# A change to a kernel

A Trainium2 kernel in raw Bass. Each change is traced through the code before it is run; then its result is given, and at the end why.

## The inputs

From the reference program:

~~~python
D_MODEL = 2048
BATCH = 1
SEQ = 256
DEPTH = 1
CHUNK = 64
Q_BLOCK = 128
ATTN_WIDTH = D_MODEL // 2
SSM_WIDTH = D_MODEL - ATTN_WIDTH
N_HEADS = 8
HEAD_DIM = ATTN_WIDTH // (2 * N_HEADS)
V_DIM = 2 * HEAD_DIM
ROT_DIM = HEAD_DIM // 4
ROPE_THETA = 500000.0
SSM_GROUP = 16
N_SSM_GROUPS = SSM_WIDTH // SSM_GROUP
SSM_STATE = 64
D_FF = 256 * ((8 * D_MODEL // 3 + 255) // 256)
IN_COLS = 3 * ATTN_WIDTH + SSM_WIDTH
N_MOD = 9
EPS = 1e-6
NEG_INF = -1e30
kernel_name = "hymba_diffattn_s5_macaron_block"
~~~

The reference program's inputs, by name, type and shape:

~~~text
x: float32 [1, 256, 2048]
c: float32 [1, 2048]
positions: int32 [1, 256]
w_ada: float32 [1, 2048, 18432]
b_ada: float32 [1, 18432]
ffn1_norm: float32 [1, 2048]
ffn1_w1: float32 [1, 2048, 5632]
ffn1_w3: float32 [1, 2048, 5632]
ffn1_w2: float32 [1, 5632, 2048]
mix_norm: float32 [1, 2048]
w_in: float32 [1, 2048, 4096]
q_norm: float32 [1, 64]
k_norm: float32 [1, 64]
lambda_q1: float32 [1, 64]
lambda_k1: float32 [1, 64]
lambda_q2: float32 [1, 64]
lambda_k2: float32 [1, 64]
attn_subln: float32 [1, 128]
ssm_a_re: float32 [1, 64, 64]
ssm_a_im: float32 [1, 64, 64]
ssm_log_dt: float32 [1, 64]
ssm_b_re: float32 [1, 64, 64, 16]
ssm_b_im: float32 [1, 64, 64, 16]
ssm_c_re: float32 [1, 64, 16, 64]
ssm_c_im: float32 [1, 64, 16, 64]
ssm_d: float32 [1, 64, 16]
w_glu: float32 [1, 1024, 1024]
b_glu: float32 [1, 1024]
ssm_out_norm: float32 [1, 1024]
w_out: float32 [1, 2048, 2048]
ffn2_norm: float32 [1, 2048]
ffn2_w1: float32 [1, 2048, 5632]
ffn2_w3: float32 [1, 2048, 5632]
ffn2_w2: float32 [1, 5632, 2048]
~~~

## The kernel

This version passes the check below. Parts that the changes do not touch are left out, as marked.

~~~python
from contextlib import ExitStack
import numpy as np
import concourse.bass as bass
from concourse import mybir
F32 = mybir.dt.float32
F32R = mybir.dt.float32r
I32 = mybir.dt.int32
ACT = mybir.ActivationFunctionType
ALU = mybir.AluOpType
AX = mybir.AxisListType
P = 128
D = 2048
T = 256
TT = T // P
KD = D // P
# ... lines 16 to 20 left out
HEADS = 8
# ... lines 22 to 29 left out
ADA_FIRST = 8
# ... lines 31 to 43 left out
Q_GLU = Q_WIN + 32
Q_OUT = Q_GLU + 4
Q_FFN2 = Q_OUT + 16
# ... lines 47 to 49 left out
J_GLU = J_WIN + 4
J_OUT = J_GLU + 1
J_FFN2 = J_OUT + 4
T_H1 = 0
T_FFN1 = 8
T_H2 = T_FFN1 + 2 * sum(THIRDS)
# ... lines 56 to 66 stand in the diff
XA_OUT = 24
XA_FFN2 = XA_OUT + 16
SSM_RD = 2
# ... lines 70 to 79 stand in the diff
          ssm_c_im, ssm_d, w_glu, b_glu, ssm_out_norm, w_out,
          ffn2_norm, ffn2_w1, ffn2_w3, ffn2_w2, out):
    ctx = ExitStack()
    with ctx:
        def sb(name, shape, dt=F32):
            return ctx.enter_context(nc.sbuf_tensor(name, [P] + shape, dt))
        def overlay(first, *specs):
            with ExitStack() as s:
                if first:
                    s.enter_context(nc.sbuf_tensor(f"skip_{specs[0][0]}", [P, first // 4], F32))
                return [s.enter_context(nc.sbuf_tensor(n, [P] + shape, dt)) for n, shape, dt in specs]
        def sem(name):
            return ctx.enter_context(nc.semaphore(name))
        X = sb("X", [TT, D])
# ... lines 94 to 102 left out
        iota_t = sb("iota_t", [T])
        cols = sb("cols", [328])
# ... lines 105 to 115 left out
        ssq = sb("ssq", [TT])
        rstd = sb("rstd", [TT])
        diag = sb("diag", [NB])
        small = sb("small", [112])
        rope_g = sb("rope_g", [2, 4, TT, 8])
        gain_col = sb("gain_col", [2])
        cs_pos = sb("cs_pos", [2, TT, 8])
        early_mask = diag[:].rearrange("p (t k) -> p t k", t=TT)
        (qt,) = overlay(0, ("qt", [8, T], F32))
        (qk_ss,) = overlay(8 * 1024, ("qk_ss", [64], F32))
        (kt,) = overlay(16 * 1024, ("kt", [8, T], F32))
        h_hi = sb("h_hi", [KD, T], F32R)
        h_lo = sb("h_lo", [KD, T], F32R)
        K = 1024
        gt_hi, gt_lo, s1, g, ada, acc, gate = overlay(
            0, ("gt_hi", [16, T], F32R), ("gt_lo", [16, T], F32R), ("s1", [TT, NB], F32),
            ("g", [TT, NB], F32), ("ada", [2, 4, NB], F32), ("acc", [2, 2, NB], F32), ("gate", [D], F32))
        (xs,) = overlay(0, ("xs", [TT, D], F32))
# ... lines 134 to 137 left out
        v_tok, ao, u_tok, q_tok, k_tok, ut = overlay(
            0, ("v_tok", [TT, AW], F32), ("ao", [TT, AW], F32), ("u_tok", [TT, SW], F32),
            ("q_tok", [TT, AW], F32), ("k_tok", [TT, AW], F32), ("ut", [8, T], F32))
        dskip, p1, p2 = overlay(8 * K, ("dskip", [SW], F32), ("p1", [2, T], F32), ("p2", [2, T], F32))
        late_cs, late_zin = overlay(8 * K, ("late_cs", [2, T], F32), ("late_zin", [2, T], F32))
        kp0, xx0, yy0, nf, ab, cs3, zin0, zz, back = overlay(
            48 * K, ("kp0", [T], F32), ("xx0", [T], F32), ("yy0", [T], F32),
            ("nf", [2, T], F32), ("ab", [T], F32), ("cs3", [3, 2, T], F32), ("zin0", [2, T], F32),
            ("zz", [2, T], F32), ("back", [2, 2, 2, T], F32))
        posi, posr, lamv, posf, chunk_c, chunk_r, ang, qkn = overlay(
            12 * K, ("posi", [TT], I32), ("posr", [T], I32), ("lamv", [4, HD], F32), ("posf", [TT], F32),
            ("chunk_c", [TT], F32), ("chunk_r", [T], F32), ("ang", [4, TT, 8], F32), ("qkn", [2, HD], F32))
        (yy1,) = overlay(2 * K, ("yy1", [T], F32))
# ... lines 151 to 157 left out
        (y_sq,) = overlay(40 * K, ("y_sq", [TT, SW], F32))
        ev_tmp, gsig0, mask, rope_t, bglu_b = overlay(
            48 * K, ("ev_tmp", [2, NB], F32), ("gsig0", [TT, NB], F32), ("mask", [TT, T], F32),
            ("rope_t", [4, P], F32), ("bglu_b", [SW], F32))
        (gsig1,) = overlay(40 * K, ("gsig1", [TT, NB], F32))
        gsig = [gsig0, gsig1]
        sm, pr, aw, at = overlay(
            24 * K, ("sm", [2, 2, T], F32), ("pr", [2, 2, T], F32), ("aw", [2, T], F32), ("at", [2, T], F32))
# ... lines 166 to 170 left out
        tr = ps("tr", 2)
# ... lines 172 to 178 left out
        job_read = [sem("job_a_read"), sem("job_b_read")]
# ... lines 180 to 184 left out
        tr_written = sem("tr_written")
        tr_hi = sem("tr_hi")
        tr_free = sem("tr_free")
# ... lines 188 to 201 left out
        ssum = sem("ssum")
        xs_ready = sem("xs_ready")
# ... lines 204 to 226 left out
        sq_read = sem("sq_read")
        qk_ready = sem("qk_ready")
        sc_half = sem("sc_half")
        sc_ready = sem("sc_ready")
        sc_read = sem("sc_read")
# ... lines 232 to 237 stand in the diff
        ang_ready = sem("ang_ready")
        trig_ready = sem("trig_ready")
        lam_in = sem("lam_in")
        lam_ex = sem("lam_ex")
        ao_ready = sem("ao_ready")
# ... lines 243 to 245 left out
        y2_ready = sem("y2_ready")
        C_ARE, C_AIM, C_LDT = 0, 32, 64
        C_COND, C_N1, C_N2, C_N3, C_OUTN, C_SUBLN = 96, 112, 128, 144, 160, 168
# ... lines 249 to 253 left out
        win_v, glu_v, wout_v = wv(w_in), wv(w_glu), wv(w_out)
# ... lines 255 to 257 left out
        def cols512(v, k, n):
            return v[:, 4 * k:4 * k + 4, bass.ds(n * NB, NB)]
# ... lines 260 to 285 left out
        def ada_done_up(layer, t, s, i):
# ... lines 287 to 292 left out
            elif s == late and layer == 1:
                return [(ADA_UP1[t], i, 1)]
            elif s == late and t == 0:
                return [(ADA_UP2, i, 0)]
            return []
        def ada_done_down(layer, t, s):
            if layer == 1 and t == 0 and s == 0:
                return [(ADA_UP1[0] + 2 * THIRDS[0] - 1, 0, 1)]
            if layer == 1 and s in (4, 8, min(12, 4 * THIRDS[t] - 1)):
                m = (s + 1) // 4 - 1
                return [(ADA_DOWN1[t] + m, 0, m % 2)]
# ... lines 304 to 310 stand in the diff
        def tile_steps(s):
            if s < FIRST_STEP:
                return []
            return range((s - FIRST_STEP) * NT // (32 - FIRST_STEP), (s + 1 - FIRST_STEP) * NT // (32 - FIRST_STEP))
        block = ctx.enter_context(nc.Block())
        @block.sync
        def _(sp):
            def load_quad(q, di, src):
                if q >= 4 or not isinstance(di, int):
                    sp.wait_ge(split, q - 3 + di)
                elif q == 0:
                    sp.wait_ge(ada_pe, ADA_FIRST)
                else:
                    sp.wait_ge(ada_fma, 12 * ADA_FIRST - 12 + 4 * q)
                sp.dma_start(raw[:, q % 4], src).then_inc(raw_landed[q % 4], 16)
            def load_ada(b, db, k):
                if 4 * b + k >= 4 * ADA_FIRST + 2 or not isinstance(db, int):
                    sp.wait_ge(ada_fma, 4 * (4 * b + k) - 4 - ADA_PE_FMA + 16 * db)
                sp.dma_start(ada[:, k % 2], cols512(ada_v, k, b + db)).then_inc(ada_landed[k % 2], 16)
            def load_first_ada(b):
                for k in range(4):
# ... lines 332 to 336 left out
                    sp.dma_start(raw[:, k], cols512(ada_v, k, b)).then_inc(raw_landed[k], 16)
# ... lines 338 to 342 left out
            sp.dma_start(small[64:96, 24:26], ssm_log_dt[0].rearrange("(r g) -> r g", g=2)).then_inc(small_in, 16)
# ... lines 344 to 360 left out
            def ffn(layer, q0, j0, t0, w1, w3, w2):
                for t, (blk, n, qu, qd, _, _) in enumerate(thirds(q0, j0, t0)):
                    def up(i):
                        def quads(ss):
                            for s in ss:
                                load_quad(qu + s, 8 * i, cols512((w1, w3)[s // 4], s % 4, blk + i))
# ... lines 367 to 382 left out
                    for s in range(4 * n):
                        load_quad(qd + s, 0, cols512(w2[:, 4 * blk:4 * (blk + n)], s % n, s // n))
# ... lines 385 to 388 left out
            for s in range(32):
                load_quad(Q_WIN + s, 0, cols512(win_v, s % 4, WIN_JOBS[s // 4]))
                if s == 4:
                    sp.wait_ge(tr_free, T_H2 + 8)
# ... lines 393 to 403 left out
                    sp.dma_start(posi[:], positions.rearrange("a (t p) -> p (a t)", p=P),
                                 allow_slow_non_contiguous=True).then_inc(mix2_in, 16)
                    sp.dma_start(posr[:], positions.to_broadcast([P, T])).then_inc(mix2_in, 16)
            for s in range(4):
                load_quad(Q_GLU + s, 0, cols512(glu_v, s % 2, s // 2))
# ... lines 409 to 415 stand in the diff
                sp.dma_start(out_v[:, :, n * NB:(n + 1) * NB], X[:, :, n * NB:(n + 1) * NB]).then_inc(out_done, 16)
            sp.wait_ge(out_done, 64)
        @block.scalar
        def _(act):
            def round_quad(q, di):
                act.wait_ge(raw_landed[q % 4], 16 * (ADA_FIRST + q // 4 + 1) + 4 * di)
                if q >= 2 or not isinstance(di, int):
                    act.wait_ge(quads_used, q - 1 + di)
                nc.scalar.activation(w_hi[:, q % 2], raw[:, q % 4], ACT.Copy).then_inc(rounded, 1)
            def save_mod(b, db):
                act.wait_ge(cols_reduced, b + db + 1)
                bank = b % 2 if isinstance(db, int) and b < ADA_FIRST else 0
                nc.scalar.activation(mod[:, bass.ds(4 * b + 4 * db, 4)], misc[:, bank, 0:4], ACT.Copy)\
                    .then_inc(mod_saved, 1)
            def h_norm(base, x_ready_n):
                if x_ready_n:
                    act.wait_ge(x_added, x_ready_n)
                else:
                    act.wait_ge(x_in, 16)
                for t in range(TT):
                    nc.scalar.activation(xs[:, t], X[:, t], ACT.Square, accum_out=ssq[:, t:t + 1]).then_inc(ssum, 1)
            def hi_scaled(bank, m, hi, k0, scale, bias):
                act.wait_ge(tr_written, bank + 1)
                for kk in range(2):
                    k = 2 * m + kk
                    last = nc.scalar.activation(hi[:, k0 + k], tr[:, bank % 2, kk * T:(kk + 1) * T], ACT.Identity,
                                                bias=bias(k), scale=scale(k))
                last.then_inc(tr_hi, 1)
            def hi_plain(bank, dst):
                act.wait_ge(tr_written, bank + 1)
                nc.scalar.activation(dst, tr[:, bank % 2], ACT.Copy).then_inc(tr_hi, 1)
            def h_make(sub, bank0, q0):
                act.wait_ge(coef, sub + 1)
                for m in range(8):
                    if m in QUADS_IN_H[sub]:
                        round_quad(q0 + QUADS_IN_H[sub][m], 0)
                    hi_scaled(bank0 + m, m, h_hi, 0, lambda k: h_scale[:, k:k + 1], lambda k: h_shift[:, k:k + 1])
                round_quad(q0 + 3, 0)
            def hi_gt(bank, dk, b):
                act.wait_ge(tr_written, bank[0] + b + 1 + bank[1])
                nc.scalar.activation(gt_hi[:, bass.ds(4 * dk + 2 * b, 2)].rearrange("p k t -> p (k t)"),
                                     tr[:, b], ACT.Copy).then_inc(tr_hi, 1)
            def save_gate(gg, n):
                act.wait_ge(gate_bcast, gg + 1)
                nc.scalar.activation(gate[:, n * NB:(n + 1) * NB], misc[:, 1], ACT.Copy).then_inc(gate_saved, 1)
            def ffn(layer, q0, j0, t0):
                for t, (blk, n, qu, qd, jp, tb) in enumerate(thirds(q0, j0, t0)):
                    def silu(i):
                        act.wait_ge(quads_used, qu + 4 + 8 * i)
                        if jp or not isinstance(i, int):
                            act.wait_ge(job_read[1], jp + i)
                        nc.scalar.activation(s1[:], acc_a[:], ACT.Silu).then_inc(job_read[0], 1)
                    def up(i):
                        peeled = isinstance(i, int)
                        for s in range(8):
                            if not (t == 0 and peeled and s < 4):
                                round_quad(qu + s, 8 * i)
# ... lines 473 to 480 left out
                    for s in range(4 * n):
                        round_quad(qd + s, 0)
# ... lines 483 to 491 left out
            def save_proj(j):
                act.wait_ge(quads_used, Q_WIN + 4 * j + 4)
                dst = (u_tok, q_tok, k_tok, v_tok)[j // 2][:, :, (j % 2) * NB:(j % 2 + 1) * NB]
                nc.scalar.activation(dst, pairs[j % 2][:], ACT.Copy).then_inc(job_read[j % 2], 1)
            def copy_bank(bank, dst):
                act.wait_ge(tr_written, bank + 1)
                nc.scalar.activation(dst, tr[:, bank % 2], ACT.Copy).then_inc(tr_free, 1)
            for i, (c0, n) in enumerate(((0, 96), (96, 73), (C_BADA, 128), (C_BADA + 128, 16))):
                act.wait_ge(cols_t, i + 1)
                nc.scalar.activation(cols[:, c0:c0 + n], tr[:, i % 2, 0:n], ACT.Copy).then_inc(cols_saved, 1)
                if i == 1:
                    act.wait_ge(cols_saved, 2)
                    nc.scalar.activation(cond[:], cols[:, C_COND:C_COND + 16], ACT.Silu).then_inc(cond_r, 1)
            act.wait_ge(cols_saved, 2)
            nc.scalar.activation(sc[:, 0], cols[:, C_LDT:C_LDT + 32], ACT.Exp).then_inc(act_c, 1)
# ... lines 507 to 517 left out
            for i in range(8):
                act.wait_ge(cols_t, 4 + i + 1)
                dst = (bt_re, bt_im)[i // 4][:, 2 * (i % 4):2 * (i % 4) + 2].rearrange("p a b -> p (a b)")
                nc.scalar.activation(dst, tr[:, i % 2, 0:256], ACT.Copy).then_inc(cols_saved, 1)
# ... lines 522 to 530 left out
            steps = [5]
# ... lines 532 to 534 left out
            def phase_parts(r):
# ... lines 536 to 541 left out
                act.wait_ge(act_c, steps[0])
                nc.scalar.activation(kp[:], kp[:], ACT.Identity, bias=magic[:, 1:2]).then_inc(parts_ready, 1)
            def angles():
# ... lines 545 to 547 left out
                act.wait_ge(act_c, steps[0])
# ... lines 549 to 551 left out
                nc.scalar.activation(small[:, 2:4], small[:, 0:2], ACT.Exp).then_inc(lam_ex, 1)
            def cos_sin(r):
# ... lines 554 to 562 left out
                act.wait_ge(act_c, steps[0])
                nc.scalar.activation(cs[r % 4][:, 0], ab[:], ACT.Sin, scale=-SIN_SCALE, bias=half_pi[:, 0:1])\
                    .then_inc(cs_ready, 1)
            def gelu(hf):
                act.wait_ge(ysum_ready, hf + 1)
                yv = u_tok[:, :, hf * NB:(hf + 1) * NB]
                nc.scalar.activation(yv, yv, ACT.Gelu_apprx_tanh).then_inc(yg_ready, 1)
            for s in range(33):
                if s >= 4:
                    round_quad(Q_WIN + s, 0)
                if s % 4 == 1 and s > 4:
                    save_proj(s // 4 - 1)
                if s == 9:
                    for m in range(4):
                        copy_bank(T_U + m, ut[:, 2 * m:2 * m + 2].rearrange("p k t -> p (k t)"))
# ... lines 578 to 592 left out
            round_quad(Q_GLU + 1, 0)
            def squares(w, tok):
                for t in range(TT):
                    if w:
                        act.wait_ge(sq_read, t + 1)
                    nc.scalar.activation(sq[:, t], tok[:, t], ACT.Square).then_inc(sq_ready, 1)
# ... lines 599 to 601 left out
            nc.scalar.activation(mask[:], early_mask, ACT.Copy).then_inc(mask_moved, 1)
# ... lines 603 to 606 left out
            def sigmoid(j):
                act.wait_ge(job_read[j], J_GLU + 1)
                nc.scalar.activation(gsig[j][:], gsig[j][:], ACT.Sigmoid).then_inc(sig_ready, 1)
            round_quad(Q_GLU + 2, 0)
            save_gate(4, 0)
            round_quad(Q_GLU + 3, 0)
            save_gate(5, 1)
            def copy_qk(w):
                for m in range(4):
                    bank = T_QK + 4 * w + m
                    act.wait_ge(tr_written, bank + 1)
                    nc.scalar.activation((qt, kt)[w][:, 2 * m:2 * m + 2].rearrange("p k t -> p (k t)"),
# ... lines 619 to 624 stand in the diff
            def exps(i):
                act.wait_ge(mx_ready, i + 1)
                st = stat(i)
                for cc in range(2):
                    last = nc.scalar.activation(pr[:, i % 2, cc], sm[:, i % 2, cc], ACT.Exp, bias=st[:, cc:cc + 1],
                                                accum_out=st[:, 2 + cc:3 + cc])
                last.then_inc(p_ready, 1)
            def output(i):
                h, t = i // 2, i % 2
# ... lines 634 to 676 stand in the diff
                nc.scalar.activation(h_hi[:, 2 * m:2 * m + 2].rearrange("p k t -> p (k t)"), tr[:, bank % 2], ACT.Copy,
                                     scale=small[:, 16:17]).then_inc(tr_hi, 1)
            for s in range(9, 16):
                round_quad(Q_OUT + s, 0)
            round_quad(Q_FFN2, 0)
            round_quad(Q_FFN2 + 1, 0)
            h_norm(2, XA_FFN2)
# ... lines 684 to 686 left out
        def _(dve):
# ... lines 688 to 695 left out
            def split_quad(q, di):
                dve.wait_ge(rounded, q + 1 + di)
                if q >= 2 or not isinstance(di, int):
                    dve.wait_ge(quads_used, q - 1 + di)
                v.tensor_tensor(w_lo[:, q % 2], raw[:, q % 4], w_hi[:, q % 2].bitcast(F32), ALU.subtract)\
                    .then_inc(split, 1)
            def ada_quad(b, db, k, buf, strict=False):
# ... lines 703 to 710 left out
                first = 4 if b < ADA_FIRST else 0
                before = 12 * b - first if b < ADA_FIRST else 16 * b - ADA_PE_FMA
                for kk in range(4):
                    n = 4 * k + kk
                    dst, w, s = acc[:, buf, n % 2], src[:, kk], cond[:, n:n + 1]
                    if n < first + 2:
                        ins = v.tensor_scalar(dst, w, s, None, ALU.mult)
                    else:
                        dve.wait_ge(ada_fma, before + 16 * db + n - 1)
                        ins = v.scalar_tensor_tensor(dst, w, s, dst, ALU.mult, ALU.add)
# ... lines 721 to 724 left out
            def coefficients(sub, norm_c):
                dve.wait_ge(mod_saved, 12 * sub + 8)
                s0 = 48 * sub
                v.tensor_tensor(h_shift[:], mod[:, s0:s0 + 16], cols[:, C_BADA + s0:C_BADA + s0 + 16], ALU.add)
                link(v.tensor_tensor(gate_col[:], mod[:, s0 + 16:s0 + 32],
                                     cols[:, C_BADA + s0 + 16:C_BADA + s0 + 32], ALU.add))
                v.scalar_tensor_tensor(h_scale[:], gate_col[:], 1.0, cols[:, norm_c:norm_c + 16], ALU.add, ALU.mult)\
                    .then_inc(coef, 1)
                dve.wait_ge(coef, sub + 1)
            def inv_rms(ins):
                ins.then_inc(rms_in, 1)
                rms[0] += 1
                dve.wait_ge(rms_out, rms[0])
            def h_norm(ss0, dst, src):
                for t in range(TT):
                    rms[0] += 1
                    dve.wait_ge(rms_out, rms[0])
                    v.tensor_scalar(dst[:, t], src[:, t], rstd[:, t:t + 1], None, ALU.mult).then_inc(xs_ready, 1)
            def lo_scaled(bank, m, hi, lo, k0, scale, bias, tmp):
                dve.wait_ge(tr_hi, hi_count(bank) + 1)
                for kk in range(2):
                    k = 2 * m + kk
                    ins = v.tensor_scalar(tmp[:, m % 2, kk * T:(kk + 1) * T], tr[:, bank % 2, kk * T:(kk + 1) * T],
                                          scale(k), bias(k), ALU.mult, ALU.add)
                link(ins)
                v.tensor_tensor(lo[:, k0 + 2 * m:k0 + 2 * m + 2].rearrange("p k t -> p (k t)"), tmp[:, m % 2],
                                hi[:, k0 + 2 * m:k0 + 2 * m + 2].rearrange("p k t -> p (k t)").bitcast(F32),
                                ALU.subtract).then_inc(tr_free, 1)
            def lo_plain(bank, hi, lo):
                dve.wait_ge(tr_hi, hi_count(bank) + 1)
                v.tensor_tensor(lo, tr[:, bank % 2], hi.bitcast(F32), ALU.subtract).then_inc(tr_free, 1)
# ... lines 756 to 762 left out
            def lo_gt(bank, dk, b):
                dve.wait_ge(tr_hi, hi_count(bank[0]) + b + 1 + bank[1])
                dst = bass.ds(4 * dk + 2 * b, 2)
                v.tensor_tensor(gt_lo[:, dst].rearrange("p k t -> p (k t)"), tr[:, b],
                                gt_hi[:, dst].rearrange("p k t -> p (k t)").bitcast(F32), ALU.subtract)\
                    .then_inc(tr_free, 1)
            def add_x(pair, pi, job_quads, n, gsem):
                dve.wait_ge(quads_used, job_quads)
                if gsem is not None:
                    dve.wait_ge(gate_saved, gsem)
                if added[0]:
                    dve.wait_ge(x_added, added[0])
                added[0] += TT
                for t in range(TT):
                    ins = v.tensor_tensor(g[:, t], pairs[pair][:, t], gate[:, n * NB:(n + 1) * NB], ALU.mult)
                ins.then_inc(job_read[pair], 1)
                dve.wait_ge(job_read[pair], pi + 1)
                for t in range(TT):
                    xn = X[:, t, n * NB:(n + 1) * NB]
                    v.tensor_tensor(xn, xn, g[:, t], ALU.add).then_inc(x_added, 1)
# ... lines 783 to 787 left out
            def ffn(layer, q0, j0, t0):
                for t, (blk, n, qu, qd, jp, tb) in enumerate(thirds(q0, j0, t0)):
                    def hidden(i, m):
                        dve.wait_ge(quads_used, qu + 8 + 8 * m)
                        dve.wait_ge(job_read[0], jp + m + 1)
                        dve.wait_ge(tr_written, tb + 2 * m)
                        v.tensor_tensor(g[:], s1[:], acc_b[:], ALU.mult).then_inc(job_read[1], 1)
# ... lines 795 to 833 left out
            v.tensor_copy(rows[64:96, 0].rearrange("p (g s) -> p g s", g=2),
                          small[64:96, 24:26].unsqueeze(2).to_broadcast([32, 2, ST])).then_inc(dt_spread, 1)
# ... lines 836 to 871 left out
            def ssm_b():
# ... lines 873 to 883 left out
                for h in range(2):
                    hp, hc = slice(64 * h, 64 * h + 64), slice(GC * h, GC * h + GC)
                    ins = v.tensor_tensor(bpad_im[hp, :, hc], prod1[hp], prod2[hp], ALU.add)
# ... lines 887 to 950 left out
            def add_du(hf):
                dve.wait_ge(y_done, 16 * hf + 16)
                dve.wait_ge(u_scaled, 1)
                for t in range(TT):
                    dst = u_tok[:, t, hf * NB:(hf + 1) * NB]
                    ins = v.tensor_tensor(dst, tr[:, t], dst, ALU.add)
                ins.then_inc(ysum_ready, 1)
            def prepare_attention():
# ... lines 959 to 982 left out
                v.tensor_reduce(small[:, 1:2], lamv[:, 2], AX.X, ALU.add).then_inc(lam_in, 1)
# ... lines 984 to 988 left out
            for s in range(33):
# ... lines 990 to 993 left out
                if s == FIRST_STEP:
                    dve.wait_ge(trig_ready, 1)
                    for w in range(2):
                        for e, (fn, half) in enumerate(((0, 0), (1, 1), (1, 0), (0, 1))):
                            ins = v.tensor_tensor(rope_g[:, w, e], cs_pos[:, fn],
# ... lines 999 to 1013 left out
            split_quad(Q_GLU + 1, 0)
            ss = qk_ss[:].rearrange("p (w t h) -> p w t h", w=2, t=TT)
            def sum_squares(w):
                for t in range(TT):
# ... lines 1018 to 1020 left out
            def rotate(w, tok):
                for t in range(TT):
# ... lines 1023 to 1028 left out
                    for e, xe in enumerate((x1, x2, x1, x2)):
                        tab = rope_g[:, w, e, t].unsqueeze(1).to_broadcast([P, 16, 8])
                        ins = v.tensor_tensor(rt[e], xe, tab, ALU.mult)
                    link(ins)
                    v.tensor_tensor(x1, rt[0], rt[1], ALU.subtract)
                    ins = v.tensor_tensor(x2, rt[2], rt[3], ALU.add)
# ... lines 1035 to 1042 left out
            split_quad(Q_GLU + 2, 0)
            rotate(0, q_tok)
            split_quad(Q_GLU + 3, 0)
            dve.wait_ge(job_read[1], J_WIN + 4)
            rotate(1, k_tok)
            def glu_sum(j):
                dve.wait_ge(quads_used, Q_GLU + 4)
                for t in range(TT):
                    ins = v.tensor_tensor(gsig[j][:, t], pairs[j][:, t], bglu_b[:, j * NB:(j + 1) * NB], ALU.add)
                ins.then_inc(job_read[j], 1)
            def glu_gate(j):
                dve.wait_ge(sig_ready, j + 1)
                yv = u_tok[:, :, j * NB:(j + 1) * NB]
                v.tensor_tensor(yv, yv, gsig[j][:], ALU.mult).then_inc(y2_ready, 1)
# ... lines 1057 to 1059 left out
            glu_gate(0)
            def maxima(i):
                st = stat(i)
                dve.wait_ge(sc_ready, i + 1)
                if i >= 2:
                    dve.wait_ge(p_ready, i - 1)
                for cc in range(2):
                    ins = v.scalar_tensor_tensor(sm[:, i % 2, cc], misc[:, i % 2, cc * T:(cc + 1) * T], HD ** -0.5,
                                                 mask[:, i % 2], ALU.mult, ALU.add)
                ins.then_inc(sc_read, 1)
                dve.wait_ge(sc_read, i + 1)
                link(v.tensor_reduce(st[:, 6:8], sm[:, i % 2], AX.X, ALU.max))
                v.tensor_scalar(st[:, 0:2], st[:, 6:8], -1.0, None, ALU.mult).then_inc(mx_ready, 1)
            def weights(i):
                st = stat(i)
# ... lines 1075 to 1113 stand in the diff
                av = ao[:, t].rearrange("p (h d) -> p h d", d=P)
# ... lines 1115 to 1128 stand in the diff
            h_norm(6, xs, X)
            h_make(2, T_H3, Q_FFN2)
            ffn(2, Q_FFN2, J_FFN2, T_FFN2)
        @block.gpsimd
        def _(pool):
# ... lines 1134 to 1140 left out
            def inv_rms(ready, n, dst, src, width):
                pool.wait_ge(ready, n)
                link(g_.tensor_scalar(dst, src, 1.0 / width, EPS, ALU.mult, ALU.add))
                g_.tensor_tensor(dst, dst, small[:, 64:64 + dst.shape[-1]], ALU.pow).then_inc(rms_out, 1)
            def h_norm(ss0, width):
                for t in range(TT):
                    inv_rms(ssum, ss0 + t + 1, rstd[:, t:t + 1], ssq[:, t:t + 1], width)
            def gate_groups(sub, first=0, end=4):
                pool.wait_ge(gate_cols, sub + 1)
                for n in range(first, end):
# ... lines 1151 to 1157 left out
            g_.memset(small[:, 64:96], -0.5)
# ... lines 1159 to 1166 left out
            g_.iota(iota_t[:], pattern=[[1, T]], base=0, channel_multiplier=0,
                    allow_small_or_imprecise_dtypes=True).then_inc(const_ready, 1)
            h_norm(0, D)
            gate_groups(0)
            h_norm(2, D)
# ... lines 1172 to 1182 left out
            pool.wait_ge(tr_written, T_U + 4)
            for t in range(TT):
                ins = g_.tensor_tensor(u_tok[:, t], u_tok[:, t], dskip[:], ALU.mult)
# ... lines 1186 to 1192 left out
                g_.tensor_tensor(bk[:, 0, 0], bk[:, 0, 0], bk[:, 0, 1], ALU.subtract)
                g_.tensor_tensor(bk[:, 1, 0], bk[:, 1, 0], bk[:, 1, 1], ALU.add).then_inc(s_ready, 1)
            pool.wait_ge(mask_moved, 1)
            gate_groups(1, 0, 1)
            for i in range(2 * TT):
# ... lines 1198 to 1204 stand in the diff
        def _(pe):
            mm = nc.tensor.matmul
            def quad(q, di, hi, lo, k0, pair, start, stop, middle=None):
                pe.wait_ge(split, q + 1 + di)
                r = q % 2
                for kk in range(4):
                    if kk == 2 and middle:
                        middle()
                    for t in range(TT):
                        st, sp_ = start and kk == 0, stop and kk == 3
                        bank = pairs[pair][:, t]
                        lh, ll = hi[:, k0 + kk, t * P:(t + 1) * P], lo[:, k0 + kk, t * P:(t + 1) * P]
                        mm(bank, lh, w_hi[:, r, kk], start=st, stop=False)
                        mm(bank, lh, w_lo[:, r, kk], start=False, stop=False)
                        last = mm(bank, ll, w_hi[:, r, kk], start=False, stop=sp_)
                last.then_inc(quads_used, 1)
            def transposes(bank, dbank, b, src):
                if isinstance(dbank, int) and bank + dbank < 2:
                    pass
                else:
                    pe.wait_ge(tr_free, bank - 1 + dbank)
                for kk in range(2):
                    for t in range(TT):
                        last = nc.tensor.transpose(tr[:, b, kk * T + t * P:kk * T + (t + 1) * P], src(kk, t), ident[:])
                last.then_inc(tr_written, 1)
            def rows_to_cols(bank0, n, tok, xs_n, srcsem, first=0):
                pe.wait_ge(srcsem, xs_n)
                for m in range(first, n):
                    transposes(bank0 + m, 0, (bank0 + m) % 2,
                               lambda kk, t: tok[:, t, (2 * m + kk) * P:(2 * m + kk + 1) * P])
            def first_quad(b):
# ... lines 1236 to 1238 left out
                for kk in range(4):
                    for j in range(4):
                        last = mm(misc[:, b % 2, j:j + 1], raw[:, 0, kk, j * P:(j + 1) * P], cond[:, kk:kk + 1],
                                  start=(kk + j == 0), stop=False)
                last.then_inc(ada_pe, 1)
            def reduce_ada(b, db, buf):
                first = isinstance(db, int) and b < ADA_FIRST
                if not first:
                    pe.wait_ge(mod_saved, b + db)
                pe.wait_ge(ada_sum, b + 1 + db)
                for j in range(4):
                    last = mm(misc[:, b % 2 if first else 0, j:j + 1], acc[:, buf, 0, j * P:(j + 1) * P], ones[:, 0:1],
                              start=not first, stop=(j == 3 or not first))
                last.then_inc(cols_reduced, 1)
# ... lines 1253 to 1257 left out
            def ffn(layer, q0, j0, t0, xs_n):
                for t, (blk, n, qu, qd, jp, tb) in enumerate(thirds(q0, j0, t0)):
                    def hidden_t(m):
                        pe.wait_ge(job_read[1], jp + m + 1)
                        for b in range(2):
                            transposes(tb + b, 2 * m, b, lambda kk, tt: g[:, tt, (2 * b + kk) * P:(2 * b + kk + 1) * P])
                    def up(i):
                        peeled = isinstance(i, int)
                        for s in range(8):
                            if s % 4 == 0 and (jp or not peeled):
                                pe.wait_ge(job_read[s // 4], jp + i)
                            if t == 0 and peeled and s < 4:
                                pe.wait_ge(tr_free, t0 - 8 + 2 * s + 2)
                            quad(qu + s, 8 * i, h_hi, h_lo, 4 * (s % 4), s // 4, s % 4 == 0, s % 4 == 3)
# ... lines 1272 to 1278 left out
                    for s in range(4 * n):
                        j, k = s // n, s % n
                        if k == 0:
                            pe.wait_ge(job_read[j % 2], jp + n + j // 2)
                            if t == 0:
                                spread_gate((0, 8)[layer - 1] + j)
                        if s == n - 1:
                            pe.wait_ge(tr_free, tb + 2 * n)
                        elif s == 0:
                            pe.wait_ge(tr_free, tb + 2 * n - 2)
# ... lines 1289 to 1296 left out
            for i, n in enumerate((96, 73, 128, 16)):
                if i >= 2:
                    pe.wait_ge(cols_saved, i - 1)
                nc.tensor.transpose(tr[:, i % 2, 0:n], rows[0:n, i], ident[0:n, 0:n]).then_inc(cols_t, 1)
            pe.wait_ge(cond_r, 1)
            first_quad(0)
            for b in range(ADA_FIRST):
# ... lines 1304 to 1306 left out
                if b == 2:
                    pe.wait_ge(b_pad, 3)
                    for i in range(8):
                        pe.wait_ge(cols_saved, 4 + i - 1)
                        src = (bpad_re, bpad_im)[i // 4]
                        for kk in range(2):
                            m = 2 * (i % 4) + kk
                            last = nc.tensor.transpose(tr[:, i % 2, kk * P:(kk + 1) * P],
                                                       src[:, 4 * m:4 * m + 4].rearrange("p a b -> p (a b)"), ident[:])
                        last.then_inc(cols_t, 1)
                if b in (3, 4):
                    for i in (2 * b - 6, 2 * b - 5):
# ... lines 1319 to 1322 left out
                        for kk in range(4):
                            last = nc.tensor.transpose(tr[:, i % 2, kk * P:(kk + 1) * P],
                                                       (cnat_re, cnat_im)[i // 2][:, 4 * (i % 2) + kk], ident[:])
                        last.then_inc(cols_t, 1)
# ... lines 1327 to 1330 left out
            def drive(r):
# ... lines 1332 to 1334 left out
                for e, bt in enumerate((bt_re, bt_im)):
                    last = mm(misc[:, r % 2, e * T:(e + 1) * T], bt[p0:p0 + 32, k], ut[p0:p0 + 32, k],
                              start=True, stop=True, tile_position=(p0, 0))
                last.then_inc(bu_ready, 1)
            def read_out(r):
# ... lines 1340 to 1342 left out
                for t in range(TT):
                    for e, ct in enumerate((c_re_t, c_im_t)):
                        last = mm(tr[:, t, 32 * (r % 16):32 * (r % 16) + 32], back[:, r % 2, e, 0, t * P:(t + 1) * P],
                                  ct[:, r], start=(e == 0), stop=(e == 1))
                last.then_inc(y_done, 1)
            for s in range(32):
                j, k = s // 4, s % 4
                if k == 0:
                    pe.wait_ge(job_read[j % 2], J_WIN + j // 2)
                if j == 0:
                    pe.wait_ge(tr_free, T_H2 + 2 * k + 2)
                steps = list(tile_steps(s))
                def middle():
                    if steps:
                        if steps[0]:
                            read_out(steps[0] - 1)
                        if len(steps) > 1 and steps[1] + 2 < NT:
                            drive(steps[1] + 2)
                if steps and steps[0] + 2 < NT:
                    drive(steps[0] + 2)
                quad(Q_WIN + s, 0, h_hi, h_lo, 4 * k, j % 2, k == 0, k == 3, middle)
                if s < 2:
                    rows_to_cols(T_H2, 6 + 2 * s, xs, 4, xs_ready, 4 + 2 * s)
                if s == 8:
                    rows_to_cols(T_U, 4, u_tok, J_WIN + 1, job_read[1])
                    pe.wait_ge(tr_free, T_U + 4)
                    drive(0)
                    drive(1)
                if len(steps) > 1:
                    read_out(steps[0])
            read_out(NT - 1)
            rows_to_cols(T_YG, 4, u_tok, 2, yg_ready)
            for s in range(4):
                j, k = s // 2, s % 2
                if k == 0:
                    pe.wait_ge(job_read[j], J_GLU)
                if j == 0:
                    pe.wait_ge(tr_free, T_YG + 2 * k + 2)
                quad(Q_GLU + s, 0, yt_hi, yt_lo, 4 * k, j, k == 0, k == 1)
                if s < 3:
                    spread_gate(4 + s) if s < 2 else rows_to_cols(T_QK, 4, q_tok, 1, qk_ready)
            spread_gate(6)
            rows_to_cols(T_QK + 4, 4, k_tok, 2, qk_ready)
            spread_gate(7)
            pe.wait_ge(tr_free, T_QK + 8)
            def scores(i):
# ... lines 1389 to 1391 left out
                for cc in range(2):
# ... lines 1393 to 1395 left out
                    mm(misc[:, i % 2, cc * T:(cc + 1) * T], qt[c0:c0 + HD, h, t * P:(t + 1) * P],
                       kt[c0:c0 + HD, h], start=True, stop=True, tile_position=(c0, 0))\
                        .then_inc((sc_half, sc_ready)[cc], 1)
            def heads_out(i):
                pe.wait_ge(at_ready, i + 1)
                for kk in range(2):
                    last = mm(tr[:, i % 2, T:T + P], at[:, i % 2, kk * P:(kk + 1) * P],
                              v_tok[:, kk, (i // 2) * P:(i // 2 + 1) * P], start=(kk == 0), stop=(kk == 1))
                last.then_inc(o_ready, 1)
            def attend(i):
# ... lines 1406 to 1445 stand in the diff
_INS = ["x", "c", "positions", "w_ada", "b_ada", "ffn1_norm", "ffn1_w1", "ffn1_w3", "ffn1_w2", "mix_norm", "w_in",
        "q_norm", "k_norm", "lambda_q1", "lambda_k1", "lambda_q2", "lambda_k2", "attn_subln", "ssm_a_re", "ssm_a_im",
        "ssm_log_dt", "ssm_b_re", "ssm_b_im", "ssm_c_re", "ssm_c_im", "ssm_d", "w_glu", "b_glu", "ssm_out_norm",
        "w_out", "ffn2_norm", "ffn2_w1", "ffn2_w3", "ffn2_w2"]
def kernel(**inputs):
# ... lines 1451 to 1460 left out
    args.append(nc.dram_tensor("out_x", (1, T, D), _mybir.dt.float32, kind="ExternalOutput").ap())
# ... lines 1462 to 1464 left out
~~~

## The check

Each version is built for the chip and then run in the instruction-level simulator with its race detector on. The run must end, and the outputs must be finite and agree with the reference within bounds. A version can fail by a data race, a semaphore race, a deadlock, NaN or inf, wrong values, a read of memory that it has not written, or a refusal by the build. The simulator fills memory that was never written with NaN and refuses most reads of bytes that still belong to an earlier tile. The race detector takes semaphore waits and drains, with what follows from them, as order. Queue order serves between TensorE's matmuls and transposes, except in the row-tile case below; on another engine it does not order a compute instruction's write after an earlier compute instruction's read, whatever the distance. It also counts as data races, when nothing orders them, two engines on one PSUM bank and 32-partition quadrant, reads included; two matmuls from different row tiles of one tiling mode into one bank and quadrant; and two Pool instructions in which different Q7 cores both read or both write the same 16 partitions, the cores being counted from each operand's start partition. A wait on an engine's compute instruction covers its earlier compute instructions. Most reads of SBUF or PSUM bytes last written under another tensor's name are refused, padding included.

## Change 1, to the kernel above

~~~diff
--- before.py
+++ after.py
@@ -56,11 +56,11 @@
 T_U = T_H2 + 8
 T_YG = T_U + 4
 T_QK = T_YG + 4
-T_A = T_QK + 8
-A_FIRST = 4
-T_Y2 = T_A + A_FIRST
-T_A2 = T_Y2 + 4
-T_AO = T_A2 + 2 * HEADS - A_FIRST
+T_Y2 = T_QK + 8
+T_AO = T_Y2 + 4
+A_FIRST = 2
+OUT_QUADS = ((0, 2), (1, 2), (0, 3), (1, 3), (2, 2), (2, 3), (3, 2), (3, 3),
+             (0, 0), (0, 1), (1, 0), (1, 1), (2, 0), (2, 1), (3, 0), (3, 1))
 T_H3 = T_AO + 4
 T_FFN2 = T_H3 + 8
 FIRST_STEP = 10
@@ -70,10 +70,8 @@
 SSM_NF = 11
 SMALL_IN = 16 * 17
 def hi_count(bank):
-    plain = ((T_U, 4), (T_QK, 8), (T_A, A_FIRST), (T_A2, 2 * HEADS - A_FIRST))
+    plain = ((T_U, 4), (T_QK, 8))
     return bank - sum(n for start, n in plain if start < bank)
-def a_bank(i):
-    return T_A + i if i < A_FIRST else T_A2 + i - A_FIRST
 def build(nc, x, c, positions, w_ada, b_ada, ffn1_norm, ffn1_w1, ffn1_w3, ffn1_w2,
           mix_norm, w_in, q_norm, k_norm, lambda_q1, lambda_k1, lambda_q2, lambda_k2,
           attn_subln, ssm_a_re, ssm_a_im, ssm_log_dt, ssm_b_re, ssm_b_im, ssm_c_re,
@@ -232,6 +230,8 @@
         mx_ready = sem("mx_ready")
         p_ready = sem("p_ready")
         a_ready = sem("a_ready")
+        wt_ready = sem("wt_ready")
+        o_done = sem("o_done")
         at_ready = sem("at_ready")
         o_ready = sem("o_ready")
         o_read = sem("o_read")
@@ -304,7 +304,7 @@
             return []
         QUADS_IN_H = [{2: 0, 4: 1, 6: 2}, {6: 2}, {6: 2}]
         def attention_steps(s):
-            i = A_FIRST + 2 * (s - 1)
+            i = A_FIRST + 2 * s
             return [i, i + 1] if A_FIRST <= i < 2 * HEADS else []
         def stat(i):
             return small[:, 96 + 8 * (i % 2):104 + 8 * (i % 2)]
@@ -409,7 +409,7 @@
             sp.wait_ge(ysum_ready, 2)
             sp.dma_start(bglu_b[:], b_glu.to_broadcast([P, SW])).then_inc(mix2_in, 16)
             for s in range(16):
-                load_quad(Q_OUT + s, 0, cols512(wout_v, 2 * (1 - s // 8) + s % 2, s // 2 % 4))
+                load_quad(Q_OUT + s, 0, cols512(wout_v, OUT_QUADS[s][1], OUT_QUADS[s][0]))
             ffn(2, Q_FFN2, J_FFN2, T_FFN2, w1b, w3b, w2b)
             for n in range(4):
                 sp.wait_ge(x_added, XA_FFN2 + 16 + 2 * n + 2)
@@ -619,6 +619,7 @@
                                          tr[:, bank % 2], ACT.Copy, scale=gain_col[:, w:w + 1]).then_inc(tr_free, 1)
             copy_qk(0)
             sigmoid(0)
+            sigmoid(1)
             save_gate(6, 2)
             copy_qk(1)
             save_gate(7, 3)
@@ -634,43 +635,41 @@
                 act.wait_ge(o_ready, i + 1)
                 nc.scalar.activation(o_sq[:, i % 2], tr[:, i % 2, T:T + P], ACT.Square,
                                      accum_out=small[:, 32 + 8 * t + h:33 + 8 * t + h])
-                nc.scalar.activation(ao[:, t, h * P:(h + 1) * P], tr[:, i % 2, T:T + P], ACT.Copy).then_inc(tr_free, 1)
+                nc.scalar.activation(ao[:, t, h * P:(h + 1) * P], tr[:, i % 2, T:T + P], ACT.Copy).then_inc(o_done, 1)
             def attend(i, aside=None):
                 if i + 1 < 2 * HEADS:
                     exps(i + 1)
                 if aside:
                     aside()
-                act.wait_ge(tr_written, a_bank(i) + 1)
+                act.wait_ge(wt_ready, i + 1)
                 if i >= 2:
                     act.wait_ge(o_ready, i - 1)
                 nc.scalar.activation(at[:, i % 2], tr[:, i % 2, 0:T], ACT.Copy).then_inc(at_ready, 1)
-                if i not in (0, A_FIRST):
+                if i not in (0, 2, 4):
                     output(i - 1)
-            exps(0)
-            sigmoid(1)
-            for i in range(A_FIRST):
-                if i >= 2:
-                    attend(i, lambda: round_quad(Q_OUT + i - 2, 0))
-                else:
-                    attend(i)
-                if i == 0:
-                    act.wait_ge(y2_ready, 2)
-                    for t in range(TT):
-                        nc.scalar.activation(y_sq[:, t], u_tok[:, t], ACT.Square, accum_out=ssq[:, t:t + 1])\
-                            .then_inc(ssum, 1)
-            output(A_FIRST - 1)
-            for m in range(4):
+                if i in (1, 3):
+                    output(i)
+            def y_hi(m):
                 hi_scaled(T_Y2 + m, m, h_hi, 8, lambda k: cols[:, C_OUTN + k:C_OUTN + k + 1],
                           lambda k: small[:, 20:21])
+            act.wait_ge(y2_ready, 2)
+            for t in range(TT):
+                nc.scalar.activation(y_sq[:, t], u_tok[:, t], ACT.Square, accum_out=ssq[:, t:t + 1]).then_inc(ssum, 1)
+            exps(0)
+            attend(0, lambda: round_quad(Q_OUT, 0))
+            attend(1)
+            y_hi(0)
+            y_hi(1)
             for s in range(8):
                 steps = attention_steps(s)
                 if steps:
                     attend(steps[0], lambda: round_quad(Q_OUT + s + 1, 0))
                     attend(steps[1])
-                elif s:
+                else:
                     round_quad(Q_OUT + s + 1, 0)
-                if attention_steps(s) and attention_steps(s)[-1] == 2 * HEADS - 1:
-                    output(2 * HEADS - 1)
+                if s == 0:
+                    y_hi(2)
+                    y_hi(3)
             for m in range(4):
                 bank = T_AO + m
                 act.wait_ge(tr_written, bank + 1)
@@ -1075,39 +1074,43 @@
                 dve.wait_ge(p_ready, i + 1)
                 link(v.reciprocal(st[:, 4:6], st[:, 2:4]))
                 if i >= 2:
-                    dve.wait_ge(tr_written, a_bank(i - 2) + 1)
+                    dve.wait_ge(wt_ready, i - 1)
                 link(v.tensor_tensor(st[:, 5:6], st[:, 5:6], small[:, 4:5], ALU.mult))
                 link(v.tensor_scalar(aw[:, i % 2], pr[:, i % 2, 0], st[:, 4:5], None, ALU.mult))
                 v.scalar_tensor_tensor(aw[:, i % 2], pr[:, i % 2, 1], st[:, 5:6], aw[:, i % 2], ALU.mult, ALU.add)\
                     .then_inc(a_ready, 1)
+            def y_lo(m):
+                lo_scaled(T_Y2 + m, m, h_hi, h_lo, 8, lambda k: cols[:, C_OUTN + k:C_OUTN + k + 1],
+                          lambda k: small[:, 20:21], ev_tmp)
+            glu_gate(1)
             dve.wait_ge(mask_moved, 1)
             maxima(0)
-            glu_gate(1)
-            for i in range(A_FIRST):
-                maxima(i + 1)
-                weights(i)
-                if i == 1:
-                    h_norm(4, u_tok, u_tok)
-                if i >= 2:
-                    split_quad(Q_OUT + i - 2, 0)
-            for m in range(4):
-                lo_scaled(T_Y2 + m, m, h_hi, h_lo, 8, lambda k: cols[:, C_OUTN + k:C_OUTN + k + 1],
-                          lambda k: small[:, 20:21], ev_tmp)
-            def out_sum(hj):
-                add_x(hj % 2, J_OUT + hj // 2, Q_OUT + 2 * hj + 2, hj % 4, 8 if hj < 4 else None)
+            h_norm(4, u_tok, u_tok)
+            maxima(1)
+            weights(0)
+            split_quad(Q_OUT, 0)
+            maxima(2)
+            weights(1)
+            y_lo(0)
+            y_lo(1)
+            def out_sum(n, used):
+                first = used <= 8
+                add_x(n % 2, J_OUT + n // 2 + (0 if first else 2), Q_OUT + used, n, 8 if first else None)
             for s in range(8):
                 steps = attention_steps(s)
                 if steps:
                     weights(steps[0])
                     maxima(steps[1])
-                if s:
-                    split_quad(Q_OUT + s + 1, 0)
+                split_quad(Q_OUT + s + 1, 0)
                 if steps:
                     weights(steps[1])
                     if steps[1] + 1 < 2 * HEADS:
                         maxima(steps[1] + 1)
-                if s % 2 == 0 and s:
-                    out_sum(s // 2 - 1)
+                if s == 0:
+                    y_lo(2)
+                    y_lo(3)
+                if s in (3, 4, 6):
+                    out_sum(*{3: (0, 3), 4: (1, 4), 6: (2, 6)}[s])
             rms[0] += 1
             dve.wait_ge(rms_out, rms[0])
             for t in range(TT):
@@ -1115,14 +1118,14 @@
                 ins = v.tensor_tensor(av, av, small[:, 32 + 8 * t:40 + 8 * t].unsqueeze(2).to_broadcast([P, 8, P]),
                                       ALU.mult)
             ins.then_inc(ao_ready, 1)
-            out_sum(3)
+            out_sum(3, 8)
             for m in range(4):
                 lo_scaled(T_AO + m, m, h_hi, h_lo, 0, lambda k: small[:, 16:17], lambda k: small[:, 20:21], ev_tmp)
             for s in range(9, 16):
                 split_quad(Q_OUT + s, 0)
                 if s % 2 == 0:
-                    out_sum(s // 2 - 1)
-            out_sum(7)
+                    out_sum(s // 2 - 5, s)
+            out_sum(3, 16)
             split_quad(Q_FFN2, 0)
             split_quad(Q_FFN2 + 1, 0)
             coefficients(2, C_N3)
@@ -1198,7 +1201,7 @@
                 inv_rms(sq_read, i + 1, qk_ss[:, 16 * i:16 * i + 16], qk_ss[:, 16 * i:16 * i + 16], HD)
             gate_groups(1, 1, 4)
             h_norm(4, SW)
-            inv_rms(tr_free, T_AO, small[:, 32:48], small[:, 32:48], P)
+            inv_rms(o_done, 2 * HEADS, small[:, 32:48], small[:, 32:48], P)
             h_norm(6, D)
             gate_groups(2)
         @block.tensor
@@ -1406,40 +1409,46 @@
                 if i + 2 < 2 * HEADS:
                     scores(i + 2)
                 pe.wait_ge(a_ready, i + 1)
-                pe.wait_ge(tr_free, a_bank(i) if i == A_FIRST else a_bank(i) - 1)
+                if i >= 2:
+                    pe.wait_ge(o_done, i - 1)
+                if i in (2, 4):
+                    pe.wait_ge(tr_free, T_Y2 + i)
                 for kk in range(2):
                     last = nc.tensor.transpose(tr[:, i % 2, kk * P:(kk + 1) * P], aw[:, i % 2, kk * P:(kk + 1) * P],
                                                ident[:])
-                last.then_inc(tr_written, 1)
-                if i not in (0, A_FIRST):
+                last.then_inc(wt_ready, 1)
+                if i not in (0, 2, 4):
                     heads_out(i - 1)
+                if i in (1, 3):
+                    heads_out(i)
+            def y_cols(first):
+                pe.wait_ge(o_done, first + 2)
+                rows_to_cols(T_Y2, first + 2, u_tok, 6, xs_ready, first)
             scores(0)
             pe.wait_ge(gate_saved, 8)
             scores(1)
-            for i in range(A_FIRST):
-                attend(i)
-            heads_out(A_FIRST - 1)
-            pe.wait_ge(tr_free, T_Y2)
-            rows_to_cols(T_Y2, 2, u_tok, 6, xs_ready)
+            attend(0)
+            attend(1)
+            y_cols(0)
             for s in range(16):
-                hj, k = s // 2, 2 * (1 - s // 8) + s % 2
-                if s % 2 == 0:
-                    pe.wait_ge(job_read[hj % 2], J_OUT + hj // 2)
-                if hj == 4:
+                n, k = OUT_QUADS[s]
+                if s in (0, 1, 4, 6) or s >= 8 and s % 2 == 0:
+                    pe.wait_ge(job_read[n % 2], J_OUT + n // 2 + (2 if s >= 8 else 0))
+                if s in (0, 2):
+                    pe.wait_ge(tr_free, T_Y2 + s + 2)
+                if s in (8, 9):
                     pe.wait_ge(tr_free, T_AO + 2 * (s - 8) + 2)
-                if s == 1:
-                    rows_to_cols(T_Y2, 4, u_tok, 6, xs_ready, 2)
-                if hj == 0:
-                    pe.wait_ge(tr_free, T_Y2 + 2 * s + 2)
                 steps = attention_steps(s)
-                quad(Q_OUT + s, 0, h_hi, h_lo, 4 * k, hj % 2, s % 2 == 0, s % 2 == 1,
+                quad(Q_OUT + s, 0, h_hi, h_lo, 4 * k, n % 2, k % 2 == 0, k % 2 == 1,
                      (lambda: attend(steps[0])) if steps else None)
                 if steps:
                     attend(steps[1])
                     if steps[1] == 2 * HEADS - 1:
                         heads_out(steps[1])
+                if s == 0:
+                    y_cols(2)
                 if s == 7:
-                    pe.wait_ge(tr_free, T_AO)
+                    pe.wait_ge(o_done, 2 * HEADS)
                     rows_to_cols(T_AO, 4, ao, 1, ao_ready)
             rows_to_cols(T_H3, 4, xs, 8, xs_ready)
             ffn(2, Q_FFN2, J_FFN2, T_FFN2, 8)
~~~

### Trace

1. Hunks in order.
 - Constants: T_A and T_A2 go, T_Y2 = T_QK + 8, T_AO = T_Y2 + 4, A_FIRST = 2, OUT_QUADS added.
 - `hi_count` loses two entries; `a_bank` goes.
 - New semaphores wt_ready and o_done.
 - `attention_steps` starts at 2 + 2s.
 - SP: order of w_out quads.
 - ACT: `sigmoid(1)` earlier; `output` increments o_done instead of tr_free; `attend` waits wt_ready; prologue and loop rewritten (tr, at, ao, y_sq, h_hi).
 - DVE: prologue, loop and `out_sum` rewritten (aw, h_lo, pairs, X).
 - Pool: the attention norm waits o_done 16.
 - PE: `attend`, `y_cols`, quad loop (tr banks, pairs, job_read).

2. Counters. tr_written and tr_free no longer count attention banks: `last.then_inc(wt_ready, 1)` and `.then_inc(o_done, 1)` replace them. T_Y2 through T_FFN2 shift by 16 in all, so bank parity is kept. `hi_count(T_Y2)` = T_Y2 - 12, which drops exactly the plain banks T_U (4) and T_QK (8). These counts agree.

3. OUT_QUADS against pairs. Quads 0 to 3 are (0,2), (1,2), (0,3), (1,3): pair 0 starts at s=0 and stops at s=2, pair 1 at s=1 and s=3. Each pair has its own banks, so the interleaved groups do not clear each other's bits (the Trainium skill's PSUM page limits a start's clearing to its bank and quadrants). `out_sum(0, 3)` waits quads_used Q_OUT + 3, after (0,3); `out_sum(1, 4)` follows (1,3); `(2, 6)` follows (2,3); `(3, 8)` follows (3,3). job_read: s=4 asks pair 0 for J_OUT + 1, given by out_sum(0); s=6 asks pair 1 for J_OUT + 1; s=8 asks pair 0 for J_OUT + 2, given by out_sum(2). At s=10, 12, 14 DVE calls n = 0, 1, 2, then `out_sum(3, 16)`; the last value is J_OUT + 4 = J_FFN2. Closed.

4. The early `sigmoid(1)`. It waits job_read[1] at J_GLU + 1, from `glu_sum(1)`. That call lies in the omitted lines 1057 to 1059, since no printed line holds it, and they precede `glu_gate(0)`. `glu_gate(1)` then gives y2_ready 2, and ACT writes y_sq over gsig1's bytes only after `act.wait_ge(y2_ready, 2)`. Closed.

5. Is the prologue cyclic? DVE: maxima(0), then h_norm, which needs Pool and ssum; ACT makes ssum before `exps(0)`, so it comes. maxima(1), weights(0) on p_ready 1, split(Q_OUT) on ACT's round in attend(0), maxima(2) on sc_ready 3 (PE attend(0)) and p_ready 1, weights(1) on p_ready 2. PE attend(1) then issues heads_out(0) and heads_out(1); ACT attend(1) runs output(0) and output(1). o_done = 2, and `y_cols(0)` with `pe.wait_ge(o_done, first + 2)` goes on. No cycle.

6. Could y transposes overwrite attention data in tr? y_cols(0) writes all 512 columns of both banks after o_done 2; ACT's reads of at 0, 1 and outputs 0, 1 are covered. attend(2) waits tr_free T_Y2 + 2, so y_hi and y_lo 0, 1 have read. y_cols(2) waits o_done 4; ACT attend(3) runs output(2) and output(3). attend(4) waits tr_free T_Y2 + 4, supplied by DVE's y_lo(2), y_lo(3) at s=0, after maxima(4). In general attend(i) waits o_done i - 1, so output(i - 2) has left the bank. Closed.

7. Buffers aw, at, pr, sm. weights(i) waits wt_ready i - 1 before aw; ACT waits o_ready i - 1 before at; exps(i) waits mx_ready i + 1, signalled after weights(i - 2) read pr; maxima(i) waits p_ready i - 1 before sm. h_hi chunks 8 to 15, written by y_hi, lie past qt's 8 KiB; the qk_ss bytes there were last used before rotate ended, ahead of xs_ready. Closed.

8. Middle trip s=3: steps [8, 9]. PE attend(8) issues heads_out(7); ACT attend(8) runs output(7). attend(9) pairs with output(8). DVE weights(8) needs exps(8), done in ACT attend(7). Consistent.

9. Last trips: attention_steps(6) = [14, 15], attention_steps(7) = []. PE attend(14) issues heads_out(13), attend(15) heads_out(14), then `if steps[1] == 2 * HEADS - 1: heads_out(steps[1])` issues heads_out(15). o_ready reaches 16.

10. Does ACT answer heads_out(15)? In `attend`, `if i not in (0, 2, 4): output(i - 1)` and `if i in (1, 3): output(i)`. By trip: i=1 gives outputs 0, 1; i=3 gives 2, 3; i=5 gives 4; then one each, up to i=15 giving 14. The removed block `if attention_steps(s) and attention_steps(s)[-1] == 2 * HEADS - 1: output(2 * HEADS - 1)` was the only call for 15. The new loop body ends with `if s == 0: y_hi(2); y_hi(3)`, and the next ACT lines are the T_AO loop. No output(15) remains, so ao for head 7, token tile 1 is never written and o_done stops at 15.

11. Who waits for 16? Pool: `inv_rms(o_done, 2 * HEADS, small[:, 32:48], ...)`. PE at s == 7: `pe.wait_ge(o_done, 2 * HEADS)`. DVE then stands at `dve.wait_ge(rms_out, rms[0])` after its loop, fed by Pool. ACT stands at `act.wait_ge(tr_written, bank + 1)` for T_AO, fed by PE's rows_to_cols behind its own wait. The only instruction that increments o_done is in `output`, and none is queued. Nothing can move.

12. Forecast: the accesses traced before s=7 are ordered by the lines named, with no earlier fault found. The missing sixteenth o_done increment is certain on every schedule, and the waits come before the unwritten ao and sum-of-squares column would be read. The run is expected to hang.

Verdict before the run: it deadlocks (chance of passing: 2 in 100).

### Result

The version deadlocked.

~~~text
DeadlockException: Deadlock detected!
simulate(): machine quiescent with 17 timeline(s) still parked — deadlock:
  core 0 I-12128: parked on SemWait { wait: SyncWait { sync_type: semaphore, id: 167, ant_name: Some("o_done"), wait_mode: sem_ge_imm, wait_value: Some(16), wait_reg: None }, receive_overhead_ns: 12 }
  core 0 I-2600: parked on SemWait { wait: SyncWait { sync_type: semaphore, id: 116, ant_name: Some("tr_written"), wait_mode: sem_ge_imm, wait_value: Some(59), wait_reg: None }, receive_overhead_ns: 8 }
  core 0 I-6184: parked on SemWait { wait: SyncWait { sync_type: semaphore, id: 141, ant_name: Some("rms_out"), wait_mode: sem_ge_imm, wait_value: Some(11), wait_reg: None }, receive_overhead_ns: 7 }
  core 0 I-7466: parked on SemWait { wait: SyncWait { sync_type: semaphore, id: 167, ant_name: Some("o_done"), wait_mode: sem_ge_imm, wait_value: Some(16), wait_reg: None }, receive_overhead_ns: 35 }
[cut]
~~~

## Trying a fix

Steps 10 and 11 found it: two timelines park on `o_done` at 16, I-6184 on `rms_out` at 11, I-2600 on `tr_written` at 59; the list is cut. ACT must queue `output(15)` after `attend(15)`. Lowering the waits would leave `ao` unwritten.

~~~diff
--- before.py
+++ after.py
@@ -666,4 +666,6 @@
                     attend(steps[0], lambda: round_quad(Q_OUT + s + 1, 0))
                     attend(steps[1])
+                    if steps[1] == 2 * HEADS - 1:
+                        output(steps[1])
                 else:
                     round_quad(Q_OUT + s + 1, 0)
~~~

At s=6 ACT queues `output(15)`, whose `o_ready` 16 comes from PE's `heads_out(15)`, issued before any wait for sixteen. `o_done` then reaches 16, releasing Pool and PE, and through them DVE and ACT. No count beyond 16 is made. The risk is a fault the hang hid in the eight later quads or the FFN, but the `job_read` and `tr_free` counts there agree, so a pass is likely. Chance of passing: 88 in 100.

The patched version passed the check.

The run confirms that the sixteenth increment was the only thing holding the queues: the patched version passes, though it was not run on a chip. The patch cures the fault. It restores `output(15)` on the scalar queue, adds no wait but that call's own one for `o_ready` at 16, and gives up neither an overlap nor a part of the change. `heads_out(15)` was already queued, so no other printed place needs mending. The try's statement that the counts in the FFN agree rested partly on left-out lines; the passing run shows no failure there.

## Why change 1 failed

The rule is that a wait hangs when the queued instructions cannot make its count, whatever the schedule. It comes from the code and the message. Before the change, a call of `output(2 * HEADS - 1)` stood in the scalar loop beside the helper, whose tests never reach the last index. A chip would hang too: the Trainium skill's page on debugging hangs lists unsatisfiable semaphore waits as a cause. Not run on a chip.

The trace in hindsight. The forecast was right, and by the real cause. Steps 10 and 11 decided it, and they hold: the count of outputs per trip, and the waits that need the missing one. The patched version bears them out.

Step 2 is false in "T_Y2 through T_FFN2 shift by 16 in all": T_Y2 went from T_QK + 12 to T_QK + 8, a shift of 4; T_AO went from T_QK + 28 to T_QK + 12, and from there on the shift is 16. Both are even, so its parity claim holds.

Step 4 rested on left-out lines for `glu_sum(1)`, and step 7 partly for the last use of qk_ss. The passing run shows no failure there. No second fault was named, and none showed.

To carry over. When a change moves or drops a pipeline's final call, or counts its completions on another semaphore, list by hand which indices the helper's conditions produce on each engine, the last one included, and compare the total with the largest wait.
